# A change to a kernel

A Trainium2 kernel in Tile. Each change is traced through the code before it is run; then its result is given, and at the end why.

## The inputs

From the reference program:

~~~python
D_MODEL = 1024
BATCH = 1
SEQ = 1024
DEPTH = 1
CHUNK = 64
EPS = 1e-6
GDN_HEADS = 4
GDN_DK = 128
GDN_DV = 128
GDN_CONV = 4
ATT_HEADS = 8
ATT_DH = 64
ATT_BAND = 9
REL_CLIP = 128
D_FF = 2816
FFN_CONV = 3
KEY_A = GDN_HEADS * GDN_DK
VAL_A = GDN_HEADS * GDN_DV
WIDTH_B = ATT_HEADS * ATT_DH
IN_SIZES = (KEY_A, KEY_A, VAL_A, VAL_A, GDN_HEADS, GDN_HEADS,
            WIDTH_B, WIDTH_B, WIDTH_B, D_MODEL, D_MODEL)
IN_SPLITS = tuple(sum(IN_SIZES[:i + 1]) for i in range(len(IN_SIZES) - 1))
D_IN = sum(IN_SIZES)
CONV_A = 2 * KEY_A + VAL_A
kernel_name = "hybrid_gdn_bandattn_convffn"
_drawn_inputs = setup_inputs
def setup_inputs(seed: int = 0) -> dict:
    key = jax.random.key(seed)
    ks = jax.random.split(key, 20)
    f32 = jnp.float32
    nrm = lambda k, shape, s: jax.random.normal(k, shape, f32) * s
    gain = lambda k, shape: 1.0 + 0.02 * jax.random.normal(k, shape, f32)
    dt = jnp.exp(jax.random.uniform(ks[4], (DEPTH, GDN_HEADS), f32, np.log(1e-3), np.log(1e-1)))
    return {
        "x": nrm(ks[0], (BATCH, SEQ, D_MODEL), 1.0),
        "norm_mix_w": gain(ks[1], (DEPTH, D_MODEL)),
        "w_in": nrm(ks[2], (DEPTH, D_MODEL, D_IN), D_MODEL ** -0.5),
        "conv_qkv_w": nrm(ks[3], (DEPTH, GDN_CONV, CONV_A), GDN_CONV ** -0.5),
        "a_log": jnp.log(jax.random.uniform(ks[5], (DEPTH, GDN_HEADS), f32, 1.0, 16.0)),
        "dt_bias": dt + jnp.log(-jnp.expm1(-dt)),
        "gdn_norm_w": gain(ks[6], (DEPTH, GDN_DV)),
        "w_branch_a": nrm(ks[7], (DEPTH, VAL_A, D_MODEL), VAL_A ** -0.5),
        "w_branch_b": nrm(ks[8], (DEPTH, WIDTH_B, D_MODEL), WIDTH_B ** -0.5),
        "rel_bias": nrm(ks[9], (DEPTH, ATT_HEADS, 2 * REL_CLIP + 1), 0.5),
        "w_out": nrm(ks[10], (DEPTH, D_MODEL, D_MODEL), D_MODEL ** -0.5),
        "norm_ffn_w": gain(ks[11], (DEPTH, D_MODEL)),
        "w_up": nrm(ks[12], (DEPTH, D_MODEL, 2 * D_FF), D_MODEL ** -0.5),
        "conv_ffn_w": nrm(ks[13], (DEPTH, FFN_CONV, 2 * D_FF), FFN_CONV ** -0.5),
        "conv_ffn_b": nrm(ks[14], (DEPTH, 2 * D_FF), 0.02),
        "w_down": nrm(ks[15], (DEPTH, D_FF, D_MODEL), D_FF ** -0.5),
        "norm_final_w": gain(ks[16], (D_MODEL,)),
    }
def setup_inputs(seed=0):
    import zlib
    import numpy as np
    out = dict(_drawn_inputs(seed))
    spreads = {}
    factors = {'norm_mix_w': 4.481,
     'gdn_norm_w': 7.719,
     'norm_ffn_w': 13.458,
     'conv_ffn_b': 13.927,
     'norm_final_w': 8.202,
     'rel_bias': 3.069}
    for name, (base, spread) in spreads.items():
        noise = np.random.default_rng([zlib.crc32(name.encode()), seed]).standard_normal(out[name].shape)
        drawn = base * np.exp(spread * noise) if base else spread * noise
        out[name] = __import__('jax').numpy.asarray(drawn.astype(out[name].dtype))
    for name, factor in factors.items():
        out[name] = (out[name] * factor).astype(out[name].dtype)
    return out
~~~

## The kernel

This version passes the check below. Parts that the changes do not touch are left out, as marked.

~~~python
import itertools
import concourse.bass as bass
import concourse.tile as tile
from concourse import bass_utils, mybir
from concourse._compat import with_exitstack
from contextlib import ExitStack
F32 = mybir.dt.float32
F32R = mybir.dt.float32r
BF16 = mybir.dt.bfloat16
AF = mybir.ActivationFunctionType
ALU = mybir.AluOpType
AX = mybir.AxisListType
PSUM = bass.MemoryType.PSUM
DRAM = bass.MemoryType.DRAM
P = 128
D = 1024
KT = D // P
T = 1024
NT = T // P
HN = 512
# ... lines 21 to 25 left out
EPS = 1e-6
# ... lines 27 to 41 left out
def hybrid_kernel(ctx: ExitStack, tc: tile.TileContext, a):
    nc = tc.nc
    last = {}
    def mm(*args, **kw):
        last["mm"] = nc.tensor.matmul(*args, **kw).ins
    def behind(key="mm"):
        return tc.issue_after(last[key])
    cst = ctx.enter_context(tc.tile_pool(name="cst", bufs=1))
    wst = ctx.enter_context(tc.tile_pool(name="wst", bufs=2))
    sml = ctx.enter_context(tc.tile_pool(name="sml", bufs=8))
    stg = ctx.enter_context(tc.tile_pool(name="stg", bufs=2))
    bigx = ExitStack()
    big = bigx.enter_context(tc.tile_pool(name="big", bufs=1))
    dp = ctx.enter_context(tc.tile_pool(name="dp", bufs=1, space=DRAM))
    BH = big.tile([P, KT, T], F32R, name="BH")
    BL = big.tile([P, KT, T], F32R, name="BL")
    ident = cst.tile([P, P], F32, name="ident")
    mhalf = cst.tile([P, 24], F32, name="mhalf")
    nc.vector.memset(mhalf, -0.5)
    def rsqrt(out, in_):
        n = in_.shape[-1]
        nc.gpsimd.tensor_tensor(out=out, in0=in_, in1=mhalf[:, 0:n], op=ALU.pow)
    def split(src, hi, lo, eng=None):
        nc.scalar.copy(hi, src)
# ... lines 66 to 79 left out
    def proj_into(ps, w, xh, xl, nk, e):
        wh, wl = w
        s = slice(e * HN, (e + 1) * HN)
        for k in range(nk):
            mm(ps[:, s], wh[:, k, :], xh[:, k, s], start=k == 0, stop=False)
            mm(ps[:, s], wh[:, k, :], xl[:, k, s], start=False, stop=False)
            mm(ps[:, s], wl[:, k, :], xh[:, k, s], start=False, stop=k == nk - 1)
    def proj(pool, w, xh, xl, nk):
        wh, wl = w
        ps = pool.tile([P, T], F32, tag="mm", name="psproj")
        for k in range(nk):
            for w_, x_, st, sp in ((wh, xh, k == 0, False), (wh, xl, False, False), (wl, xh, False, k == nk - 1)):
                for e in range(2):
                    s = slice(e * HN, (e + 1) * HN)
                    mm(ps[:, s], w_[:, k, :], x_[:, k, s], start=st, stop=sp)
# ... lines 95 to 99 left out
    def proj_half(w, xh, xl, nk, e, ps=None):
        wh, wl = w
        if ps is None:
            ps = psP.tile([P, HN], F32, tag="p", name="psph")
        s = slice(e * HN, (e + 1) * HN)
        for k in range(nk):
            mm(ps, wh[:, k, :], xs(xh, k, s), start=k == 0, stop=False)
            mm(ps, wh[:, k, :], xs(xl, k, s), start=False, stop=False)
            mm(ps, wl[:, k, :], xs(xh, k, s), start=False, stop=k == nk - 1)
            if side:
                with behind():
                    side.pop(0)()
            if k in at:
                at.pop(k)()
        return ps, s
    def norm_tile(t, xt, wb, pool, psum, tag):
        junk = pool.tile([P, D], F32, tag="nh", name="junk")
        ssq = sml.tile([P, 1], F32, tag="ssq", name="ssq")
        nc.scalar.activation(junk, xt, AF.Square, accum_out=ssq)
        ms = sml.tile([P, 1], F32, tag="ms", name="ms")
        nc.vector.tensor_scalar(out=ms, in0=ssq, scalar1=1.0 / D, scalar2=EPS, op0=ALU.mult, op1=ALU.add)
        rs = sml.tile([P, 1], F32, tag="rs", name="rs")
        rsqrt(rs, ms)
        ht = pool.tile([P, D], F32, tag="nh", name="ht")
        nc.vector.scalar_tensor_tensor(out=ht, in0=xt, scalar=rs, in1=wb, op0=ALU.mult, op1=ALU.mult)
        s = slice(t * P, (t + 1) * P)
        for e in range(2):
            ps = psum.tile([P, HN], F32, tag=tag, name="pst")
            for i in range(4):
                k = 4 * e + i
                nc.tensor.transpose(out=ps[:, i * P:(i + 1) * P], in_=ht[:, k * P:(k + 1) * P], identity=ident)
            pv = ps.rearrange("p (k t) -> p k t", t=P)
            ks = slice(4 * e, 4 * e + 4)
            nc.scalar.copy(BH[:, ks, s], pv)
            nc.vector.tensor_tensor(out=BL[:, ks, s], in0=pv, in1=BH.bitcast(F32)[:, ks, s], op=ALU.subtract)
    psx = ExitStack()
    psP = psx.enter_context(tc.tile_pool(name="psP", bufs=2, space=PSUM))
    psy = ExitStack()
    psa = psy.enter_context(tc.tile_pool(name="psa", bufs=3, space=PSUM))
    psc = psy.enter_context(tc.tile_pool(name="psc", bufs=3, space=PSUM))
    dO = dp.tile([GH, P, T], F32, name="dO")
    dG = dp.tile([2 * KT, P, T], F32, name="dG")
    def gate(i):
        w = load_w(a["w_tiles"][4 * GH + 12 + i])
        gt = stg.tile([P, T], F32, tag="gt", name="gt")
        for e in range(2):
            ps, s = proj_half(w, BH, BL, KT, e)
            nc.vector.tensor_mul(gt[:, s], ps, rb[:, s])
# ... lines 148 to 152 left out
    gates = itertools.chain.from_iterable(gate(i) for i in range(2 * KT))
    def weave(main, fill, n_main, n_fill):
        done = 0
        for i, _ in enumerate(main):
            while done * n_main < (i + 1) * n_fill:
                next(fill, None)
                done += 1
        for _ in fill:
# ... lines 161 to 163 left out
    gp = gx.enter_context(tc.tile_pool(name="gp", bufs=1, reuse_waits="tile"))
    gc = gx.enter_context(tc.tile_pool(name="gc", bufs=1, reuse_waits="tile"))
    gd = gx.enter_context(tc.tile_pool(name="gd", bufs=2, space=DRAM))
    warm = gp.tile([P, HN], BF16, tag="O", name="warm")
    nc.vector.memset(warm, 0.0)
    psw = psc.tile([P, HN], F32, tag="c", name="pswarm")
    for _ in range(WARM):
        mm(psw, warm[:, 0:P], warm, start=True, stop=True)
    ones2 = gc.tile([P, P], F32, name="ones2")
    nc.vector.memset(ones2, 1.0)
    prm = gc.tile([P, 129], F32, name="prm")
    nc.sync.dma_start(prm, a["prm"])
    nw = prm[:, 49:57]
    rb = cst.tile([P, T], F32, name="rb")
    ws = []
    def first_x(e, step, weights={}):
        s = slice(e * HN, (e + 1) * HN)
        for q in range(2):
            xT = gp.tile([P, 4, HN], F32, tag="WQ", name="xT", bufs=3)
            for j in range(4):
                k = 4 * q + j
                if j % step == 0:
                    nc.sync.dma_start(xT[:, j:j + step, :],
                                      a["xT"][k * P:(k + step) * P, s].rearrange("(k p) t -> p k t", p=P))
                for w_, k0, k1 in weights.get(k, ()):
                    first_w(w_, slice(k0, k1))
                nc.scalar.activation(BH[:, k, s], xT[:, j, :], AF.Copy, scale=nw[:, k:k + 1])
# ... lines 191 to 198 stand in the diff
            nc.sync.dma_start(xt, a["x"][(4 * e + i) * P:(4 * e + i + 1) * P, :])
            ssq = sml.tile([P, 1], F32, tag="ssq", name="ssq")
            nc.scalar.activation(xt, xt, AF.Square, accum_out=ssq)
            ms = sml.tile([P, 1], F32, tag="ms", name="ms")
            nc.vector.tensor_scalar(out=ms, in0=ssq, scalar1=1.0 / D, scalar2=EPS, op0=ALU.mult, op1=ALU.add)
            rs = sml.tile([P, 1], F32, tag="rs", name="rs")
# ... lines 205 to 212 stand in the diff
    def first_w(w_, k):
        wraw, whi, wlo, src = ws[w_]
        nc.sync.dma_start(wraw[:, k], a["w_tiles"][src][:, k])
        split(wraw[:, k], whi[:, k], wlo[:, k], nc.vector)
    first_x(0, 1, {0: ((0, 0, 2), (1, 0, 2), (2, 0, 2)), 2: ((0, 2, 4), (1, 2, 4), (2, 2, 4)),
# ... lines 218 to 224 stand in the diff
    nc.vector.tensor_copy(wba2[:, :, 0:8], wba)
    nc.vector.tensor_tensor(out=wba2[:, :, 8:16], in0=wba, in1=wba2.bitcast(F32)[:, :, 0:8], op=ALU.subtract)
    cw = prm[:, 0:48].rearrange("p (t j) -> p t j", j=4)
    nc.vector.tensor_scalar_mul(prm[:, 0:49], prm[:, 0:49], 0.5)
    gnw = prm[:, 48:49]
    dtb = prm[:, 57:61]
    nea = prm[:, 61:65]
# ... lines 232 to 238 stand in the diff
    chA, chB = cm[:, 384:512], cm[:, 512:640]
    cn = gc.tile([P, 384], F32, name="cn")
# ... lines 241 to 254 stand in the diff
        psg = psa.tile([P, HN], F32, tag="a", name="psbat")
        for p in range(NT):
            mm(psg[:, p * 8:(p + 1) * 8], baf[0:32, p * P:(p + 1) * P], fold, start=True, stop=True)
        bav = psg[:, 0:64].rearrange("p (n c) -> p n c", c=8)
        beta = gc.tile([P, NT, GH], F32, name="beta")
        nc.scalar.activation(beta, bav[:, :, 0:GH], AF.Exp, scale=-1.0)
        nc.vector.tensor_scalar_add(beta, beta, 1.0)
        nc.vector.reciprocal(beta, beta)
        tt = gc.tile([P, NT, GH], F32, name="tt")
        nc.vector.tensor_tensor(out=tt, in0=bav[:, :, GH:8], in1=dtb.unsqueeze(1).broadcast_to([P, NT, GH]), op=ALU.add)
        mx = gc.tile([P, NT, GH], F32, name="mx")
        nc.vector.tensor_scalar_max(mx, tt, 0.0)
        na = gc.tile([P, NT, GH], F32, name="na")
        nc.vector.scalar_tensor_tensor(out=na, in0=mx, scalar=-2.0, in1=tt, op0=ALU.mult, op1=ALU.add)
        y = gc.tile([P, NT, GH], F32, name="y")
        nc.scalar.activation(y, na, AF.Exp)
        u1 = gc.tile([P, NT, GH], F32, name="u1")
        nc.vector.tensor_scalar_add(u1, y, 1.0)
        lnu = gc.tile([P, NT, GH], F32, name="lnu")
        nc.scalar.activation(lnu, u1, AF.Ln)
        dl = gc.tile([P, NT, GH], F32, name="dl")
        nc.vector.scalar_tensor_tensor(out=dl, in0=u1, scalar=-1.0, in1=y, op0=ALU.add, op1=ALU.subtract)
        ru = gc.tile([P, NT, GH], F32, name="ru")
# ... lines 278 to 282 left out
        nc.vector.tensor_tensor(out=g, in0=lnu, in1=nea.unsqueeze(1).broadcast_to([P, NT, GH]), op=ALU.mult)
# ... lines 284 to 287 left out
        nc.scalar.copy(mleR, mle)
        mgtR = gc.tile([P, P], F32R, name="mgtR")
        nc.scalar.copy(mgtR, mgt)
        psd = psa.tile([P, HN], F32, tag="a", name="psdec")
# ... lines 292 to 305 left out
    for i in range(2):
        t_ = gp.tile([P, NT, P], F32, name=f"ptA{i}")
        ptA.append(t_)
    for i in range(1):
        t_ = gp.tile([P, NT, P], F32, name=f"zt{i}")
        zts.append(t_)
    Kds = []
    for i in range(2):
        t_ = gp.tile([P, NT, 2, P], F32, name=f"Kd{i}")
        Kds.append(t_)
    def bc3(ap, n):
        return ap.unsqueeze(2).broadcast_to([P, NT, n])
    def conv_silu(ti, out, w=None, ps0=None):
        w = w or load_w(a["w_tiles"][ti])
        tail = sml.tile([P, 4], F32, tag="tail", name="tail")
        for e in range(2):
            ps, s = ps0(e) if ps0 else proj_half(w, BH, BL, KT, e)
# ... lines 323 to 327 left out
            nc.vector.tensor_mul(u[:, 4:], ps, rb[:, s])
# ... lines 329 to 332 left out
            for j in (1, 2, 3):
                nc.vector.scalar_tensor_tensor(out=acc, in0=u[:, 4 - j:4 - j + HN], scalar=cw[:, ti, 3 - j:4 - j],
                                               in1=acc, op0=ALU.mult, op1=ALU.add)
# ... lines 336 to 341 left out
            nc.vector.scalar_tensor_tensor(out=o, in0=th, scalar=1.0, in1=acc, op0=ALU.add, op1=ALU.mult)
            yield
    def gdn_qkv(h, w=(None, None, None), ps0=(None, None, None)):
        WQ = gp.tile([P, NT, 256], F32, tag="WQ", name="WQ", bufs=3)
        kf = gw.tile([P, T], F32, tag="kf", name="kf")
        vf = gw.tile([P, T], F32, tag="vf", name="vf")
# ... lines 348 to 351 left out
    def gdn_prep(c):
# ... lines 353 to 356 left out
        for m_, n_ in zip(m64, ("gs", "gi")):
# ... lines 358 to 360 left out
            en.tensor_tensor(out=gh, in0=m_, in1=bc3(ghi.bitcast(F32)[:, :, h], CH), op=ALU.mult)
            en.tensor_tensor(out=gl, in0=m_, in1=bc3(glo.bitcast(F32)[:, :, h], CH), op=ALU.mult)
            gms.append((gh.rearrange("p n j -> p (n j)"), gl.rearrange("p n j -> p (n j)")))
# ... lines 364 to 373 left out
        for e in range(2):
            psk = psa.tile([P, HN], F32, tag="a", name="psk")
            for i in range(4):
                p = 4 * e + i
                nc.tensor.transpose(out=psk[:, i * P:(i + 1) * P], in_=kf[:, p * P:(p + 1) * P], identity=ident)
            pks.append(psk.rearrange("p (n d) -> p n d", d=P))
            nc.scalar.copy(nKs[:, 4 * e:4 * e + 4, :], pks[e])
            for i in range(4):
                nc.scalar.activation(jk, nKs[:, 4 * e + i, :], AF.Square, accum_out=ssk[:, 4 * e + i:4 * e + i + 1])
        nc.gpsimd.tensor_scalar_add(ssk, ssk, EPS)
        rsqrt(rk, ssk)
# ... lines 385 to 388 left out
    def gdn_prep2(c):
        h, WQ, kf, vf, nKs, Vs, nks, bv, nb, gms, m64 = (c[n] for n in ("h", "WQ", "kf", "vf", "nKs", "Vs", "nks", "bv", "nb", "gms", "m64"))
        for e in range(2):
            psv = psa.tile([P, HN], F32, tag="a", name="psv")
            for i in range(4):
                p = 4 * e + i
                nc.tensor.transpose(out=psv[:, i * P:(i + 1) * P], in_=vf[:, p * P:(p + 1) * P], identity=ident)
            nc.scalar.copy(Vs[:, 4 * e:4 * e + 4, :], psv.rearrange("p (n d) -> p n d", d=P))
        psd = psa.tile([P, HN], F32, tag="a", name="psd")
        mm(psd, mleR, gms[0][0], start=True, stop=False)
        mm(psd, mleR, gms[0][1], start=False, stop=True)
# ... lines 400 to 402 left out
        nc.gpsimd.tensor_tensor(out=mb, in0=ngt64.unsqueeze(1).broadcast_to([P, NT, CH]), in1=bc3(nb, CH), op=ALU.mult)
        psd2 = psa.tile([P, HN], F32, tag="a", name="psd2")
        mm(psd2, mgtR, gms[1][0], start=True, stop=False)
        mm(psd2, mgtR, gms[1][1], start=False, stop=True)
        decT = gp.tile([P, NT, CH], F32, tag="decT", name="decT")
        last["exp"] = nc.scalar.activation(decT.rearrange("p n j -> p (n j)"), psd2, AF.Exp).ins
        nc.vector.tensor_tensor(out=decT, in0=decT, in1=m64[1], op=ALU.mult)
        psG = psa.tile([P, HN], F32, tag="a", name="psG")
# ... lines 411 to 415 left out
        nc.vector.tensor_tensor(out=nL, in0=psG.rearrange("p (n j) -> p n j", j=CH), in1=decb, op=ALU.mult)
        nc.gpsimd.tensor_tensor(out=nL, in0=nL, in1=mb, op=ALU.mult)
# ... lines 418 to 424 left out
        psQ = psa.tile([P, HN], F32, tag="a", name="psQ")
# ... lines 426 to 430 left out
        with behind("exp"):
            for p in range(NT):
                for e in range(2):
                    r = slice(e * CH, (e + 1) * CH)
# ... lines 435 to 438 left out
        for e in range(2):
            r = slice(e * CH, (e + 1) * CH)
            nc.vector.tensor_tensor(out=pt[r, :, (1 - e) * CH:(2 - e) * CH],
                                    in0=psQ[r].rearrange("p (n j) -> p n j", j=CH), in1=decT[r], op=ALU.mult)
        c["pt"] = pt
    def gdn_solve_start(c):
        Zt = gp.tile([P, 8, 32], F32, tag="Zt", name="Zt")
        tmp = gp.tile([P, 8, 32], F32, tag="tmp", name="tmp")
        nc.vector.tensor_copy(tmp, E8)
        nc.vector.tensor_copy(Zt[:, :, 0:1], E8[:, :, 0:1])
        c.update(Zt=Zt, tmp=tmp)
        solve_step(c, 1)
    def solve_step(c, i):
        Zt, tmp, Lr = c["Zt"], c["tmp"], c["Lr"]
        nc.vector.tensor_tensor(out=tmp[:, :, 0:i], in0=Zt[:, :, 0:i],
                                in1=Lr[:, i:i + 1, 0:i].broadcast_to([P, 8, i]), op=ALU.mult)
        nc.vector.tensor_reduce(out=Zt[:, :, i:i + 1], in_=tmp[:, :, 0:i + 1], axis=AX.X, op=ALU.add)
    def gdn_solve(c):
        for i in range(2, 32):
            solve_step(c, i)
        Zt = c["Zt"]
        dZ = gd.tile([4, NT, 32, 32], F32, tag="dZ", name="dZ")
        nc.sync.dma_start(bass.AP(tensor=dZ.tensor, offset=dZ.offset, ap=[[256, P], [1, 256]]),
                          Zt.rearrange("p a c -> p (a c)"))
        zt = zts[0]
        for b in (1, 3, 0, 2):
            r = slice(b * 32, (b + 1) * 32)
            nc.sync.dma_start(zt[r, :, r], dZ[b].rearrange("n a c -> a n c"))
    def gdn_apply(c):
        nL, zt = c["nL"], zts[0]
        Z11 = gp.tile([P, NT, 32], F32, tag="Z11", name="Z11")
        psx1 = psa.tile([P, HN], F32, tag="a", name="psB1")
        B1 = gp.tile([P, NT, 32], F32, tag="B1", name="B1")
        psx2 = psa.tile([P, HN], F32, tag="a", name="psZ21")
        rr = [(slice(e * CH, e * CH + 32), slice(e * CH + 32, (e + 1) * CH)) for e in range(2)]
        for r0, r1 in rr:
            nc.vector.transpose(out=Z11[r0], in_=zt[r0, :, r0])
# ... lines 476 to 478 left out
        for r0, r1 in rr:
            nc.scalar.copy(B1[r0].rearrange("p n j -> p (n j)"), psx1[r0, 0:256])
        for p in range(NT):
            for r0, r1 in rr:
                mm(psx2[r0, p * 32:(p + 1) * 32], Z11[r0, p, :], B1[r0, p, :], start=True, stop=True)
        for r0, r1 in rr:
            nc.scalar.copy(zt[r0, :, r1], psx2[r0, 0:256].rearrange("p (n j) -> p n j", j=32))
        WQ, nKs, Vs = c["WQ"], c["nKs"], c["Vs"]
        U = gp.tile([P, NT, P], F32, tag="U", name="U")
        for q in range(2):
            n = slice(4 * q, 4 * q + 4)
            psW = psa.tile([P, HN], F32, tag="a", name="psW")
# ... lines 491 to 493 left out
            for e in range(2):
                nc.scalar.copy(WQ[:, n, e * 192:e * 192 + CH], w4[:, :, e, :])
            psU = psa.tile([P, HN], F32, tag="a", name="psU")
            for i in range(4):
                mm(psU[:, i * P:(i + 1) * P], zt[:, 4 * q + i, :], Vs[:, 4 * q + i, :], start=True, stop=True)
            nc.scalar.copy(U[:, n, :], psU.rearrange("p (n d) -> p n d", d=P))
        c["U"] = U
    def gdn_chain(c):
        h, WQ, U, Kd, pt = c["h"], c["WQ"], c["U"], c["Kd"], c["pt"]
        O = gp.tile([P, NT, P], F32, tag="O", name="O")
        c["O"] = O
        S = gp.tile([P, P], F32, tag="S", name="S", bufs=3)
        nc.vector.memset(S, 0.0)
        for p in range(NT):
            for e in range(2):
                r = slice(e * CH, (e + 1) * CH)
                rx = slice((1 - e) * CH, (2 - e) * CH)
                ps = psc.tile([P, P], F32, tag="c", name="psws")
# ... lines 512 to 514 left out
                ps2 = psc.tile([P, P], F32, tag="c", name="pss")
                mm(ps2, Kd[:, p, e, :], U[:, p, :], start=True, stop=True)
                S2 = gp.tile([P, P], F32, tag="S", name="S", bufs=3)
                last["dve"] = nc.vector.scalar_tensor_tensor(out=S2, in0=S, scalar=eg[:, 3 + e, p, h:h + 1], in1=ps2,
                                                             op0=ALU.mult, op1=ALU.add).ins
                S = S2
            ps3 = psc.tile([P, P], F32, tag="c", name="pso")
# ... lines 522 to 524 left out
    def gdn_z(c):
        h = c["h"]
        w = load_w(a["w_tiles"][3 * GH + h])
        zs = gp.tile([P, T], F32, tag="zs", name="zs")
        for e in range(2):
            ps, s = proj_half(w, BH, BL, KT, e)
            th = gw.tile([P, HN], F32, tag="th", name="zth", bufs=2)
            nc.vector.tensor_mul(zs[:, s], ps, rb[:, s])
            nc.scalar.activation(th, zs[:, s], AF.Tanh, scale=0.5)
            if e:
                c["zf"]()
            def zf(th=th, s=s):
                with behind():
                    nc.vector.scalar_tensor_tensor(out=zs[:, s], in0=th, scalar=1.0, in1=zs[:, s], op0=ALU.add,
                                                   op1=ALU.mult)
            c["zf"] = zf
            yield
        c["zs"] = zs
    def gdn_qnorm(c):
        sqq = gp.tile([P, NT, P], F32, tag="zs", name="sqq")
        nc.scalar.activation(sqq, c["WQ"][:, :, 64:192], AF.Square)
        psn = psc.tile([P, 256], F32, tag="c", name="psn")
        def sums():
            for j in range(4):
                mm(psn[j * 32:(j + 1) * 32], ones2[:, 0:32], sqq[:, 2 * j:2 * j + 2, :].rearrange("p n t -> p (n t)"),
                   start=True, stop=True)
        side.append(sums)
        c["psn"] = psn
    def gdn_qnorm2(c):
        sn = gp.tile([P, 256], F32, tag="B1", name="sn")
        nc.scalar.copy(sn, c["psn"])
# ... lines 556 to 562 left out
    def gdn_rms(c):
        O, sx = c["O"], c["sx"]
        sq = gp.tile([P, NT], F32, tag="sqo", name="sqo", bufs=2)
        jk = gp.tile([P, P], F32, tag="jk", name="jk")
        for p in range(NT):
            nc.scalar.activation(jk, O[:, p, :], AF.Square, accum_out=sq[:, p:p + 1])
        nc.vector.tensor_scalar(out=sx, in0=sx, scalar1=EPS, scalar2=EPS * 128.0 * 128.0, op0=ALU.add, op1=ALU.mult)
        m = gp.tile([P, NT], F32, tag="mo", name="mo", bufs=2)
        nc.vector.tensor_add(m, sq, sx)
        nc.vector.tensor_scalar_mul(m, m, 1.0 / 128.0)
        r = gp.tile([P, NT], F32, tag="ro", name="ro", bufs=2)
        rsqrt(r, m)
        for p in range(NT):
            nc.scalar.activation(O[:, p, :], O[:, p, :], AF.Copy, scale=r[:, p:p + 1])
    def gdn_out(c):
        h, O, zs = c["h"], c["O"], c["zs"]
        oaT = stg.tile([P, T], F32, tag="gt", name="oaT")
        for q in range(2):
            ps = psc.tile([P, HN], F32, tag="c", name="psoT")
            for i in range(4):
                nc.tensor.transpose(out=ps[:, i * P:(i + 1) * P], in_=O[:, 4 * q + i, :], identity=ident)
            s = slice(q * HN, (q + 1) * HN)
            pv = ps.rearrange("p (n e t) -> p n e t", e=2, t=CH)
            zv = zs[:, s].rearrange("p (n e t) -> p n e t", e=2, t=CH)
            ov = oaT[:, s].rearrange("p (n e t) -> p n e t", e=2, t=CH)
            for e in range(2):
# ... lines 589 to 601 stand in the diff
                return first[i], slice(0, HN)
            pool, tag = ((psa, "a"), (psa, "a"), (psc, "c"))[i]
            return proj_half(ws[i], BH, BL, KT, e, pool.tile([P, HN], F32, tag=tag, name="psph"))
        return ps
# ... lines 606 to 613 stand in the diff
        next(steps[1])
        next(steps[2])
    beta, g, ghi, glo, mleR, mgtR, eg, neg0, ngt64 = decays()
    for h in range(-1, GH):
        i_s = h + 1
        more = h + 2 < GH
        with tc.high_priority(offset=PRI):
            steps_c = gdn_chain(cs[h]) if h >= 0 else iter(())
            if h + 1 < GH:
                for _ in range(C1[i_s]):
                    next(steps_c, None)
                gdn_prep(cs[h + 1])
                for _ in range(C2[i_s]):
                    next(steps_c, None)
                if h >= 0:
                    with behind():
                        gdn_prep2(cs[h + 1])
                for _ in range(C3[i_s]):
                    next(steps_c, None)
                if h >= 0:
                    with behind("dve"):
                        gdn_solve_start(cs[h + 1])
            for _ in steps_c:
                pass
            if h >= 0 and h + 1 < GH:
                gdn_solve(cs[h + 1])
        if h >= 0:
            for _ in cs[h].get("z") or gdn_z(cs[h]):
                pass
# ... lines 643 to 645 left out
        if more:
            c, steps = gdn_qkv(h + 2)
            cs.append(c)
            cs[h + 1]["z"] = gdn_z(cs[h + 1])
            fill = steps + fill + [itertools.islice(cs[h + 1]["z"], 1)]
        fill = itertools.chain(*fill)
        n = 0
        while True:
            if h + 1 < GH and n == QN[i_s]:
                gdn_qnorm(cs[h + 1])
            if h + 1 < GH and n == APP[i_s]:
                def apply(c=cs[h + 1]):
                    with tc.high_priority(offset=PRI), behind():
# ... lines 659 to 663 left out
            got = next(fill, "end") != "end"
# ... lines 665 to 673 left out
            if n == PR0 and h < 0:
                with tc.high_priority(offset=PRI), behind():
# ... lines 676 to 678 left out
            if h >= 0 and n == OUT[i_s]:
                with tc.high_priority(offset=PRI), behind():
                    gdn_out(cs[h])
            n += 1
            if not got and n > 8:
# ... lines 684 to 692 left out
    obT = obp2.tile([P, 4, T], F32, name="obT")
# ... lines 694 to 699 left out
    for i in range(2):
# ... lines 701 to 705 left out
        PT.append((ph, pl))
    W0 = 4 * GH
    Kls = {}
    def lows(i):
        if i not in Kls:
            Kls[i] = [(aq0, aq1)[i].tile([P, T], F32R, name=f"Kl{j}") for j in range(2)]
# ... lines 712 to 714 left out
    def att_qkv(pr, c):
        c["pr"] = pr
        aq = (aq0, aq1)[pr % 2]
        Q = [aq.tile([P, T], F32R, tag=f"Q{j}", name=f"Q{j}") for j in range(2)]
        Kh = [aq.tile([P, T], F32R, tag=f"Kh{j}", name=f"Kh{j}") for j in range(2)]
# ... lines 720 to 723 left out
        def scaled(w, e):
            ps, s = proj_half(w, BH, BL, KT, e)
            u = ap_.tile([P, HN], F32, tag="u", name="u", bufs=2)
            nc.vector.tensor_mul(u, ps, rb[:, s])
            return u, s
        def q_half(w, e):
            ps, s = scaled(w, e)
            for j in range(2):
                r = slice(j * 64, (j + 1) * 64)
                x = slice((1 - j) * 64, (2 - j) * 64)
                nc.scalar.activation(Q[j][r, s], ps[r], AF.Copy, scale=0.125)
                nc.vector.scalar_tensor_tensor(out=Q[j][x, s], in0=ps[r], scalar=0.125, in1=Q[j].bitcast(F32)[r, s],
                                               op0=ALU.mult, op1=ALU.subtract)
        def k_half(w, e):
            ps, s = scaled(w, e)
            for j in range(2):
                r = slice(j * 64, (j + 1) * 64)
                x = slice((1 - j) * 64, (2 - j) * 64)
                nc.scalar.copy(Kh[j][r, s], ps[r])
                nc.scalar.copy(Kh[j][x, s], ps[r])
                nc.vector.tensor_tensor(out=Kl[j][r, s], in0=ps[r], in1=Kh[j].bitcast(F32)[r, s], op=ALU.subtract)
        def v_half(e):
            ps = psP.tile([P, HN], F32, tag="p", name="psvt")
            for t in range(4):
                nc.tensor.transpose(out=ps[:, t * P:(t + 1) * P], in_=vT[e][:, t * P:(t + 1) * P],
                                    identity=ident)
            pv = ps.rearrange("p (n j d) -> p n j d", j=2, d=64)
            n = slice(4 * e, 4 * e + 4)
            for j in range(2):
                nc.scalar.copy(V[:, n, j * 192:j * 192 + 64], pv[:, :, j, :])
# ... lines 754 to 772 left out
    def att_head(c, j):
# ... lines 774 to 776 left out
        own = slice(j * 64, (j + 1) * 64)
# ... lines 778 to 781 left out
        def scores(t):
# ... lines 783 to 786 left out
            pss = psS.tile([P, T], F32, tag="s", name="pss")
            pieces = ((0, 384), (384, 640)) if nk == 5 else ((0, max(n, 256)),)
            q = Q[:, t * P:(t + 1) * P]
            for s0, s1 in pieces:
                ks = slice(k0 * P + s0, k0 * P + s1)
                mm(pss[:, o + s0:o + s1], q, Kh[:, ks], start=True, stop=False)
            for s0, s1 in pieces:
                ks = slice(k0 * P + s0, k0 * P + s1)
                mm(pss[:, o + s0:o + s1], q, Kl[:, ks], start=False, stop=True)
            Sb = ap_.tile([P, BAND], F32, tag="Sb", name="Sb", bufs=3)
            st_ = sml.tile([P, 4], F32, tag="ast", name="ast")
            nc.vector.tensor_tensor_reduce(out=Sb[:, 0:n], in0=pss[:, o:o + n], in1=bias[:, BAND - n:BAND],
                                           scale=1.0, scalar=0.0, op0=ALU.add, op1=ALU.max,
# ... lines 800 to 805 left out
        def weighted(t, Sb, nk, k0):
            gq, e = t // 2, t % 2
            ph, pl = PT[gq % 2]
            es = slice(e * P, (e + 1) * P)
            for i0 in range(0, nk, 3):
                m = min(3, nk - i0)
                psp = psT.tile([P, 384], F32, tag="t", name="psp")
                for i in range(m):
                    nc.tensor.transpose(out=psp[:, i * P:(i + 1) * P], in_=Sb[:, (i0 + i) * P:(i0 + i + 1) * P],
                                        identity=ident)
                s0 = k0 + i0 - (2 * gq - 4)
                pv = psp[:, 0:m * P].rearrange("p (n q) -> p n q", q=P)
                nc.scalar.copy(ph[:, s0:s0 + m, es], pv)
                nc.vector.tensor_tensor(out=pl[:, s0:s0 + m, es], in0=pv, in1=ph.bitcast(F32)[:, s0:s0 + m, es],
                                        op=ALU.subtract)
        def values(gq):
# ... lines 822 to 828 left out
            oth = slice((1 - j) * 64, (2 - j) * 64)
            out = obT[own, pr, gq * 256:(gq + 1) * 256]
            nc.scalar.copy(out, pso[oth])
# ... lines 832 to 834 left out
    def att_pair(c):
        todo = []
        pv = []
        def turn():
            w, x, v = todo.pop(0)
            w(x)
            if v:
                pv.append(v)
            elif pv:
                pv.pop(0)()
        for j in range(2):
            for sc, wt, v in att_head(c, j):
                todo.append((wt, sc(), v))
# ... lines 848 to 856 left out
    def load_oa(k, pool):
        oh.append(pool.tile([P, T], F32R, name=f"oh{k}"))
        ol.append(pool.tile([P, T], F32R, name=f"ol{k}"))
        oaT = stg.tile([P, T], F32, tag="gt", name="oaT")
# ... lines 861 to 863 left out
    for _ in att_qkv(0, c):
# ... lines 865 to 878 left out
    def load_wout(k, pool):
        raw = wst.tile([P, KT, P], F32, tag="raw", name="woraw")
        nc.sync.dma_start(raw.rearrange("p k c -> p (k c)"), a["w_out"][k * P:(k + 1) * P, :])
        hi = pool.tile([P, D], F32R, name=f"woh{k}")
        lo = pool.tile([P, D], F32R, name=f"wol{k}")
# ... lines 884 to 889 left out
    bh = [mw.tile([P, T], F32R, name=f"bh{k}") for k in range(4)]
    bl = [mw.tile([P, T], F32R, name=f"bl{k}") for k in range(4)]
# ... lines 892 to 894 left out
    for o in range(KT):
        wa = load_w(a["w_ba_t"][o])
        wb_ = load_w(a["w_bb_t"][o])
        for e in range(2):
# ... lines 899 to 901 left out
            nc.sync.dma_start(tb, dG[KT + o][:, e * HN:(e + 1) * HN])
            ps, s = proj_half(wa, oh, ol, 4, e)
            nc.vector.scalar_tensor_tensor(out=ta, in0=ta, scalar=1.0, in1=ps, op0=ALU.add, op1=ALU.mult)
            ps, s = proj_half(wb_, bh, bl, 4, e)
            nc.vector.scalar_tensor_tensor(out=tb, in0=tb, scalar=1.0, in1=ps, op0=ALU.add, op1=ALU.mult)
            nc.vector.tensor_add(ta, ta, tb)
            split(ta, BH[:, o, s], BL[:, o, s], nc.vector)
        if o % 2 == 1:
            wout.append(load_wout(o // 2, wo1))
# ... lines 911 to 913 left out
    stp = ctx.enter_context(tc.tile_pool(name="stp", bufs=1, side="right", reuse_waits="tile"))
# ... lines 915 to 918 left out
    for k in range(4, KT):
        wout.append(load_wout(k, wo2))
# ... lines 921 to 923 left out
    h0, h1 = slice(0, HN), slice(HN, T)
    k0, k1 = slice(0, 4), slice(4, 8)
    dX = dp.tile([NT, P, D], F32, name="dX")
    nc.sync.dma_start(rb, a["norm_ffn_w"].partition_broadcast(P))
    def ps_tile(name):
        return psF.tile([P, HN], F32, tag="mm", name=name)
    def out_tile(t, fill=None):
        xt = stg.tile([P, D], F32, tag="gt", name="xt2")
        nc.sync.dma_start(xt, a["x"][t * P:(t + 1) * P, :])
        s = slice(t * P, (t + 1) * P)
        for es in (h0, h1):
            ps = ps_tile("psout")
            for k in range(KT):
                for l_, i, st_, sp in ((BH, 0, k == 0, False), (BH, 1, False, False), (BL, 0, False, k == KT - 1)):
                    mm(ps, l_[:, k, s], wout[k][i][:, es], start=st_, stop=sp)
                if fill and es is h1 and k == 3:
                    with behind():
                        next(fill)
            nc.vector.scalar_tensor_tensor(out=xt[:, es], in0=ps, scalar=0.5, in1=xt[:, es], op0=ALU.mult, op1=ALU.add)
# ... lines 943 to 945 left out
    def norm_operands_(t, xt, pool, tag):
        ht = pool.tile([P, D], F32, tag=tag, name="ht", bufs=4 if tag == "y" else 2)
        ssq = sml.tile([P, 1], F32, tag="ssq", name="ssq")
        nc.scalar.activation(ht, xt, AF.Square, accum_out=ssq)
        ms = sml.tile([P, 1], F32, tag="ms", name="ms")
        nc.vector.tensor_scalar(out=ms, in0=ssq, scalar1=1.0 / D, scalar2=EPS, op0=ALU.mult, op1=ALU.add)
        rs = sml.tile([P, 1], F32, tag="rs", name="rs")
        rsqrt(rs, ms)
        nc.vector.scalar_tensor_tensor(out=ht, in0=xt, scalar=rs, in1=rb, op0=ALU.mult, op1=ALU.mult)
        yield
        pv = []
        for ks in (k0, k1):
            ps = ps_tile("pst")
            for i in range(4):
                nc.tensor.transpose(out=ps[:, i * P:(i + 1) * P], in_=ht[:, (ks.start + i) * P:(ks.start + i + 1) * P],
                                    identity=ident)
            pv.append(ps.rearrange("p (k t) -> p k t", t=P))
        yield pv
        s = slice(t * P, (t + 1) * P)
        if t < 4:
            hf = wst.tile([P, KT, P], F32, tag="lo", name="hf")
            for ks, p in zip((k0, k1), pv):
                nc.scalar.copy(BH[:, ks, s], p)
                nc.vector.tensor_tensor(out=BL[:, ks, s], in0=p, in1=BH.bitcast(F32)[:, ks, s], op=ALU.subtract)
# ... lines 970 to 988 left out
    def norm_operands(t, xt, pool, tag, by_steps=False):
        steps = norm_operands_(t, xt, pool, tag)
        if by_steps:
            return steps
        for _ in steps:
# ... lines 994 to 1055 left out
        (wh, wl), (xh, xl) = w, Xb[x]
# ... lines 1057 to 1069 left out
    V, S, G, Q = Pinned(nc.vector), Pinned(nc.scalar), Pinned(nc.gpsimd), Pinned(nc.sync)
# ... lines 1071 to 1158 left out
    for i, t in enumerate(order):
        if t == order[-1]:
# ... lines 1161 to 1165 left out
            steps = up_operands(o, S, G)
# ... lines 1167 to 1188 left out
    for _ in up_gates(o1, S, V, fw):
# ... lines 1190 to 1210 left out
    for _ in range(2):
# ... lines 1212 to 1222 left out
    for _ in steps:
        pass
    steps = steps1
# ... lines 1226 to 1252 left out
    for _ in steps:
        pass
    for _ in up_gates(nxt, S, G):
        pass
    steps = up_operands(nxt, S, G)
# ... lines 1258 to 1276 left out
    for _ in steps:
        pass
    ys.append(p.yu)
    after = up_load(3, Q)
# ... lines 1281 to 1337 left out
    def down_mm(ps, s, t, start, stop, es=slice(0, HN), **kw):
        ah, al, j = opa[s]
        wh, wl = opw[s]
# ... lines 1341 to 1350 left out
    def down_step(s):
        pi, f = divmod(s, FH)
        q, ai, ac, first, dest = plan[pi]
# ... lines 1354 to 1363 left out
    for n in range(2, FT):
# ... lines 1365 to 1371 left out
        steps = up_operands(nxt, S, G) if more else iter(())
# ... lines 1373 to 1452 left out
    for t_ in ("p1", "q"):
        whs.append(stp.tile([P, HN], F32R, tag=t_, name="wdh", bufs=2))
        wls.append(stp.tile([P, HN], F32R, tag=t_, name="wdl", bufs=2))
# ... lines 1456 to 1460 left out
    for _ in a_sums(ys[0], p.yu, FH - 1):
# ... lines 1462 to 1485 left out
    def final(t, ssqs):
        ms = sml.tile([P, 1], F32, tag="ms", name="msf")
        V.tensor_scalar(out=ms, in0=ssqs[0], scalar1=1.0 / D, scalar2=EPS, op0=ALU.mult, op1=ALU.add)
        for i, q_ in enumerate(ssqs[1:]):
            m2 = fd.tile([P, 1], F32, tag=f"ms{i}", name="msf", bufs=4)
            V.scalar_tensor_tensor(out=m2, in0=q_, scalar=1.0 / D, in1=ms, op0=ALU.mult, op1=ALU.add)
            ms = m2
        rs = sml.tile([P, 1], F32, tag="rs", name="rsf")
# ... lines 1494 to 1506 left out
    def norm_steps():
        ssq, rs = {}, {}
        for i in range(6):
            if i < 4:
                ssq[i] = sml.tile([P, 1], F32, tag="ssq", name="ssqf")
# ... lines 1512 to 1522 left out
    for k in range(2, (NS + 1) // 2):
# ... lines 1524 to 1526 left out
        while loads and loads[0][0] <= s + 1:
            _, d_, s_ = loads.pop(0)
# ... lines 1529 to 1533 left out
        for _ in range(min(3, len(evac))):
# ... lines 1535 to 1539 left out
        for _ in range(2):
# ... lines 1541 to 1543 left out
    for _ in normed:
# ... lines 1545 to 1553 left out
    ssqs = [[s0] for s0 in s0s]
# ... lines 1555 to 1626 left out
~~~

## The check

Each version is built for the chip and then run in the instruction-level simulator with its race detector on. The run must end, and the outputs must be finite and agree with the reference within bounds. A version can fail by a data race, a semaphore race, a deadlock, NaN or inf, wrong values, a read of memory that it has not written, or a refusal by the build. The simulator fills memory that was never written with NaN and refuses most reads of bytes that still belong to an earlier tile. Tile gives a tile its slot at its first write; tiles of one tag take their slots in the order in which the code first writes them, while other ready work may be reordered; a deadlock over slots is found when the kernel is built.

## Change 1, to the kernel above

~~~diff
--- before.py
+++ after.py
@@ -191,8 +191,7 @@
                 nc.vector.scalar_tensor_tensor(out=BL[:, k, s], in0=xT[:, j, :], scalar=nw[:, k:k + 1],
                                                in1=BH.bitcast(F32)[:, k, s], op0=ALU.mult, op1=ALU.subtract)
     def first_rms(e):
-        s = slice(e * HN, (e + 1) * HN)
-        psr = psa.tile([P, HN], F32, tag="a", name="psrb")
+        dgs = []
         for i in range(4):
             pool, tag = ((gp, "U"), (gp, "Lr"), (stg, "gt"), (stg, "gt"))[i]
             xt = pool.tile([P, D], F32, tag=tag, name="xt")
@@ -205,8 +204,15 @@
             rsqrt(rs, ms)
             dg = gp.tile([P, P], F32, tag=("Zt", "tmp", "Z11", "B1")[i], name="dg")
             nc.vector.tensor_scalar_mul(dg, ident, rs)
-            mm(psr[:, i * P:(i + 1) * P], ones2, dg, start=True, stop=True)
-        nc.scalar.copy(rb[:, s], psr)
+            dgs.append(dg)
+        def rms():
+            s = slice(e * HN, (e + 1) * HN)
+            psr = psa.tile([P, HN], F32, tag="a", name="psrb")
+            with behind():
+                for i in range(4):
+                    mm(psr[:, i * P:(i + 1) * P], ones2, dgs[i], start=True, stop=True)
+            nc.scalar.copy(rb[:, s], psr)
+        return rms
     for pool, tags, src in ((wst, ("raw", "hi", "lo"), GH), (wst, ("raw", "hi", "lo"), 0),
                             (gw, ("kf", "nKs", "Vs"), 2 * GH)):
         ws.append([pool.tile([P, KT, P], dt, tag=tg, name="wf") for dt, tg in zip((F32, F32R, F32R), tags)] + [src])
@@ -218,7 +224,7 @@
                    4: ((0, 4, 8), (1, 4, 8), (2, 4, 8))})
     ws = [w_[1:3] for w_ in ws]
     nc.sync.dma_start(ident, a["consts"][:, 0:P])
-    first_rms(0)
+    rms = [first_rms(0)]
     wba = prm[:, 65:129].rearrange("p (k c) -> p k c", c=8)
     wba2 = gp.tile([P, KT, 32], F32R, tag="mb", name="wba2")
     nc.vector.memset(wba2.bitcast(F32), 0.0)
@@ -232,7 +238,24 @@
     nc.scalar.activation(nea, nea, AF.Exp)
     nc.vector.tensor_scalar_mul(nea, nea, -1.0)
     first_x(1, 2)
-    first_rms(1)
+    baf = gp.tile([P, T], F32, tag="zs", name="baf")
+    def ba_half(e):
+        s = slice(e * HN, (e + 1) * HN)
+        psb = psc.tile([P, HN], F32, tag="c", name="psba")
+        for k in range(KT):
+            mm(psb[0:32], wba2[:, k, :], BH[:, k, s], start=k == 0, stop=False)
+            mm(psb[0:32], wba2[:, k, :], BL[:, k, s], start=False, stop=k == KT - 1)
+        rms[e]()
+        nc.vector.tensor_mul(baf[0:32, s], psb[0:32], rb[0:32, s])
+    first = [psP.tile([P, HN], F32, tag="p", name="psph") for _ in range(2)]
+    first.append(psc.tile([P, HN], F32, tag="c", name="psph"))
+    for k in range(KT):
+        for (wh, wl), ps in zip(ws, first):
+            mm(ps, wh[:, k, :], BH[:, k, 0:HN], start=k == 0, stop=False)
+            mm(ps, wh[:, k, :], BL[:, k, 0:HN], start=False, stop=False)
+            mm(ps, wl[:, k, :], BH[:, k, 0:HN], start=False, stop=k == KT - 1)
+    ba_half(0)
+    rms.append(first_rms(1))
     cm = gp.tile([P, 640], F32, tag="O", name="cm")
     nc.sync.dma_start(cm, a["consts"][:, P:P + 640])
     mle, mle_sw, mgt = cm[:, 0:128], cm[:, 128:256], cm[:, 256:384]
@@ -241,14 +264,6 @@
     nc.sync.dma_start(cn, a["consts"][:, P + 640:P + 1024])
     mle64, mgt64 = cn[:, 0:64], cn[:, 64:128]
     E8 = cn[:, 128:384].rearrange("p (a c) -> p a c", c=32)
-    baf = gp.tile([P, T], F32, tag="zs", name="baf")
-    def ba_half(e):
-        s = slice(e * HN, (e + 1) * HN)
-        psb = psc.tile([P, HN], F32, tag="c", name="psba")
-        for k in range(KT):
-            mm(psb[0:32], wba2[:, k, :], BH[:, k, s], start=k == 0, stop=False)
-            mm(psb[0:32], wba2[:, k, :], BL[:, k, s], start=False, stop=k == KT - 1)
-        nc.vector.tensor_mul(baf[0:32, s], psb[0:32], rb[0:32, s])
     fold = gc.tile([32, 8], F32, name="fold")
     nc.sync.dma_start(fold, a["fold"])
     def decays():
@@ -589,13 +604,6 @@
                 nc.vector.scalar_tensor_tensor(out=ov[:, :, e, :], in0=pv[:, :, 1 - e, :], scalar=gnw[:, 0:1],
                                                in1=zv[:, :, e, :], op0=ALU.mult, op1=ALU.mult)
         nc.sync.dma_start(dO[h], oaT)
-    first = [psP.tile([P, HN], F32, tag="p", name="psph") for _ in range(2)]
-    first.append(psc.tile([P, HN], F32, tag="c", name="psph"))
-    for k in range(KT):
-        for (wh, wl), ps in zip(ws, first):
-            mm(ps, wh[:, k, :], BH[:, k, 0:HN], start=k == 0, stop=False)
-            mm(ps, wh[:, k, :], BL[:, k, 0:HN], start=False, stop=False)
-            mm(ps, wl[:, k, :], BH[:, k, 0:HN], start=False, stop=k == KT - 1)
     def first_half(i):
         def ps(e):
             if e == 0:
@@ -606,8 +614,6 @@
     c, steps = gdn_qkv(0, ws, [first_half(i) for i in range(3)])
     cs = [c]
     for e in range(2):
-        if e == 0:
-            ba_half(e)
         next(steps[0])
         if e == 1:
             ba_half(e)
~~~

### Trace

1. Hunks, in the diff's order.
   - 191: `first_rms` no longer takes a PSUM tile up front. It collects `dgs`.
   - 204: the four `ones2` matmuls and `nc.scalar.copy(rb[:, s], psr)` move into a returned closure `rms`. This touches pool psa tag "a" and `rb`.
   - 218: `rms = [first_rms(0)]` keeps the closure without running it.
   - 232: `baf`, `ba_half`, `first` and the first-projection matmuls move up. `ba_half` gains `rms[e]()`. `ba_half(0)` runs here, then `rms.append(first_rms(1))`. This touches psP tag "p", psc tag "c", gp tag "zs" and the dg tags.
   - 241: the old `baf` and `ba_half` go.
   - 589: the old `first` and its matmuls go.
   - 606: `if e == 0: ba_half(e)` goes. `next(steps[0])` followed by `if e == 1: ba_half(e)` stays.

2. Who owns the dg tiles, now that they outlive the loop? The tags are ("Zt", "tmp", "Z11", "B1")[i], and gp has bufs=1. Trip e=0 writes four tiles of [P, P] fp32. They are read by the four matmuls in `rms[0]()`, which runs inside `ba_half(0)`. Only afterwards does `first_rms(1)` write the next tile of each tag, so each tag sees write, read, write in code order. Within one call the four tags differ, so keeping four alive needs no second slot. The e=1 set is read in `rms[1]()`. The next printed users are `Zt` and `tmp` in `gdn_solve_start`, `Z11` and `B1` in `gdn_apply`, and `sn` in `gdn_qnorm2`, all called later. No tag is rewritten before its readers appear.

3. The xt slots: gp "U", gp "Lr", and stg "gt" twice with bufs=2. Each xt is consumed by its own Square with `accum_out=ssq` inside the loop, as before. `ssq`, `ms` and `rs` come from sml with bufs=8, and each dg is computed at once from its `rs`. Deferral does not extend these lifetimes.

4. Do the operands of the earlier matmuls exist where they now stand? `wba2` gets its memset and two vector writes after `rms = [first_rms(0)]` and before `first_x(1, 2)`, so `ba_half(0)` finds it written. `BH[:, k, 0:HN]` and `BL` come from `first_x(0, ...)`. `ws` is already rebound to its (hi, lo) pairs, which matches `for (wh, wl), ps in zip(ws, first)`. `ones2` was memset near the warm-up and `ident` was loaded before `first_rms(0)`. `baf` is made before `ba_half` uses it. All of these names are bound in time.

5. PSUM slots. psP has 2 slots: `first[0]` and `first[1]`. psc has 3: `pswarm`, `first[2]` and `psba` of e=0. psa has 3: `psrb` of e=0. psP, psa and psc make 8 banks in all, unchanged. `psba` of e=0 is released by the `tensor_mul` into `baf`, whose other operand `rb[0:32, 0:512]` is written in the line before, by `rms[0]()`. The `first` tiles are held until the e=0 trips of the three steps. The next psc requests are `psba` of e=1 and the psph of i=2; the slots of `pswarm` and of `psba` e=0 can serve them. No circular hold appears.

6. `with behind():` in `rms`. `last["mm"]` is then the last `ba_half` matmul, and the edge runs from it to the later `ones2` matmuls on the same engine. It points backwards in code order, so it makes no cycle. In `psr` each matmul has start=True on disjoint columns [i*128, (i+1)*128). A later start clears only has_written bits and not data, as the Trainium skill states on its PSUM page, and nothing accumulates there, so the four results survive.

7. Now every reader of `rb`, since its writer moved. `rb = cst.tile([P, T], F32, name="rb")` is written in two halves. Half 0 (columns 0:512) is written in `rms[0]()`, called from `ba_half(0)` before the step loop. Half 1 (columns 512:1024) is written only in `rms[1]()`, and its only printed call is through `ba_half(1)`. Does every reader of half 1 come after that call?

8. The loop by hand.
   - e=0: `next(steps[0])` starts the generator made by `gdn_qkv(0, ws, [first_half(i) ...])`. In `conv_silu`, `ps0(0)` returns `first[i], slice(0, HN)`, and `nc.vector.tensor_mul(u[:, 4:], ps, rb[:, s])` reads columns 0:512, already written. It runs to `yield`. `if e == 1` is false. `next(steps[1])` and `next(steps[2])` do the same.
   - e=1: `next(steps[0])` resumes the body with e=1. `ps0(1)` returns `proj_half(ws[i], BH, BL, KT, 1, ...)`, whose s is slice(512, 1024). The same `tensor_mul` is then traced with `rb[:, 512:1024]`. Only when `next` returns is `ba_half(1)` called, and with it `rms[1]()` and the copy into `rb[:, 512:1024]`.

   So the first read of half 1 precedes its only write in code order.

9. Could dependency tracking repair the order? The vector read is traced first and the scalar copy second, so the hazard recorded is a write after a read. The copy waits for the multiply, not the reverse. `high_priority` does not enclose this loop. The bytes of half 1 have no printed writer before this point: the first form ran `first_rms(1)` with its copy right after `first_x(1, 2)`, and that copy has moved. The later `nc.sync.dma_start(rb, a["norm_ffn_w"]...)` comes far too late. No later rewrite reaches the values already formed in `u`.

10. What is unseen: 323 to 327, 329 to 332 and 336 to 341 in `conv_silu`, and 348 to 351 in `gdn_qkv`. The printed `yield` stands after the multiply and after the write of `o`, and `steps` is indexed 0 to 2 alongside three `ps0` entries. On the printed lines, `steps[0]` is therefore one of the three convolutions with its e=1 body running whole in one `next`.

11. What those bytes hold: `rb` lies in the bufs=1 pool `cst`, open from the start. Its slot was given by the write of half 0, and the tile is its own name, so no earlier tile's data is expected there. The bytes are never-written memory, filled with NaN. The multiply would carry NaN into `u`, `acc` and the first convolution's second half, and onwards to the output. `steps[1]` and `steps[2]` at e=1 come after `ba_half(1)` and read good values, so a single stream is hit.

12. Weighing. Slots, tags, PSUM starts and operand dtypes close. The fault in step 8 is fixed by the trace order and holds on every schedule: vector reads `rb[:, 512:1024]` before anything has written it. The cause is a read of unwritten memory, with NaN as its direct symptom. The forecast is a failure at that read, with NaN turning up as the next likeliest label.

Verdict before the run: it reads memory that it has not written, or goes out of bounds (chance of passing: 5 in 100).

### Result

The version read memory that it had not written, or went out of bounds.

~~~text
RuntimeError: Attempt to read data for sbuf tensor rb_114 (id: 13) accessed memory that's uninitialized
~~~

## Trying a fix

Step 8 of the trace found this fault. The tensor `rb_114` of the message is the `rb` tile: at e=1, `next(steps[0])` multiplies by `rb[:, 512:1024]` before `ba_half(1)` reaches `rms[1]()`. The repair can place that call before the first of the three convolutions.

~~~diff
--- before.py
+++ after.py
@@ -615,7 +615,7 @@
     cs = [c]
     for e in range(2):
-        next(steps[0])
         if e == 1:
             ba_half(e)
+        next(steps[0])
         next(steps[1])
         next(steps[2])
~~~

`rms[1]()` now writes half 1 of `rb` before any convolution reads it, while half 0 keeps its earlier write in `ba_half(0)`. The e=1 `psba` can take the slot of `pswarm`, and `psrb` asks for psa before the projections do, so no circular hold shows. The deferred matmuls stay deferred. What remains is a second fault hidden in left-out lines or in the moved tiles' slots, which seems unlikely. Chance of passing: 90 in 100.

The patched version passed the check.

The pass bears out the order in step 8; the patched version was not run on a chip. The patch cures the fault: the write of half 1 now precedes its first read. The deferral into `rms` stays. Given up is the place of the `ba_half(1)` matmuls behind the first e=1 projection, which now follows them in code order. Calling `rms[1]()` alone there, and dropping that call from `ba_half(1)`, should also mend it (not run).

## Why change 1 failed

The deciding rule is that a tile's bytes must be written, in code order, before a vector instruction such as this multiply reads them; it comes from the code's order and the message. The kernel before the change also ran `next(steps[0])` ahead of `ba_half(1)`, but there `first_rms(0)` and `first_rms(1)` had each copied their half before the loop. A chip would also be harmed: the multiply would use whatever bytes lay there in place of the row scale (not run).

The trace in hindsight. Step 8 decided it, by running the loop at e=1. Step 9 rightly adds that tracking orders the copy after the read. Steps 7 and 8 go too far in calling the copy in `rms[1]()` the only write of half 1: the later `nc.sync.dma_start(rb, a["norm_ffn_w"]...)`, which step 9 names, writes it too, but too late to matter. Step 10 rested on left-out lines for `steps[0]` being a convolution, and steps 7 and 9 on no other write of `rb` being hidden. The uninitialised read of `rb` agrees with both, and so does the pass of the patched version, which changes nothing but the place of the `ba_half(1)` call. The failing result also settles step 11's doubt: the bytes were unwritten, not another tile's, and the run stopped at the read before any NaN was reported.

To carry over. When a tile's write is deferred into a closure, find where each half's closure is called and compare that with the first read of that half, stepping generators by hand up to their `yield`.
